# A change to a kernel

A Trainium2 kernel in Tile. Each change is traced through the code before it is run; then its result is given, and at the end why.

## The inputs

From the reference program:

~~~python
D_MODEL = 1024
BATCH = 1
SEQ = 256
DEPTH = 2
A_PAIRS = ((128, 1), (512, 4), (2048, 16))
A_GROUPS = len(A_PAIRS)
A_HEADS = 4
A_HEAD_DIM = 128
A_GROUP_WIDTH = A_HEADS * A_HEAD_DIM
A_QKV_WIDTH = A_GROUPS * A_GROUP_WIDTH
A_OUT = A_GROUP_WIDTH
A_BLOCK = 128
ROPE_THETA = 500000.0
ROT_DIM = A_HEAD_DIM // 4
B_HEAD_DIM = 128
B_HEADS = D_MODEL // B_HEAD_DIM
B_WIDTH = B_HEADS * B_HEAD_DIM
CONV_K = 4
CHUNK = 64
IN_WIDTHS = (A_QKV_WIDTH, A_QKV_WIDTH, A_QKV_WIDTH,
             3 * B_WIDTH,
             B_WIDTH,
             B_HEADS,
             B_HEADS,
             D_MODEL, D_MODEL)
N_IN = int(sum(IN_WIDTHS))
IN_SPLITS = [int(s) for s in np.cumsum(IN_WIDTHS)[:-1]]
D_FF = 2816
N_EXPERTS = 8
TOP_K = 2
D_EXPERT = 3584
N_DENSE = (DEPTH + 1) // 2
N_MOE = DEPTH // 2
DN_ALPHA = (2 * DEPTH) ** 0.25
DN_BETA = (8 * DEPTH) ** -0.25
LN_EPS = 1e-5
RMS_EPS = 1e-6
kernel_name = "hybrid_dilated_attn_gated_deltanet_moe_deepnorm"
~~~

The reference program's inputs, by name, type and shape:

~~~text
x: float32 [1, 256, 1024]
positions: int32 [1, 256]
w_in: float32 [2, 1024, 10768]
conv_w: float32 [2, 4, 3072]
a_log: float32 [2, 8]
dt_bias: float32 [2, 8]
dn_norm_w: float32 [2, 128]
w_branch_a: float32 [2, 512, 1024]
w_branch_b: float32 [2, 1024, 1024]
w_out: float32 [2, 1024, 1024]
ln1_g: float32 [2, 1024]
ln1_b: float32 [2, 1024]
ffn_w_gate: float32 [1, 1024, 2816]
ffn_w_up: float32 [1, 1024, 2816]
ffn_w_down: float32 [1, 2816, 1024]
router_w: float32 [1, 1024, 8]
moe_w_gate: float32 [1, 8, 1024, 3584]
moe_w_up: float32 [1, 8, 1024, 3584]
moe_w_down: float32 [1, 8, 3584, 1024]
ln2_g: float32 [2, 1024]
ln2_b: float32 [2, 1024]
~~~

## The kernel

This version passes the check below. Parts that the changes do not touch are left out, as marked.

~~~python
import math
from contextlib import ExitStack
import numpy as np
import concourse.bass as bass
import concourse.tile as tile
from concourse import mybir
F32 = mybir.dt.float32
F32R = mybir.dt.float32r
BF16 = mybir.dt.bfloat16
I32 = mybir.dt.int32
U32 = mybir.dt.uint32
AF = mybir.ActivationFunctionType
OP = mybir.AluOpType
AX = mybir.AxisListType
PSUM = bass.MemoryType.PSUM
P = 128
D = 1024
S = 256
DEPTH = 2
ALPHA = (2 * DEPTH) ** 0.25
LN_EPS = 1e-5
RMS_EPS = 1e-6
D_FF = 2816
NE = 8
D_EXP = 3584
RANKS = (0, 1, 5, 2, 6, 3, 7, 4)
NARROW = (1, 2, 3, 4)
NEG = -1.0e30
C_QB, C_Z, C_BA, C_GA, C_GB = 4608, 7680, 8704, 8720, 9744
INV_FREQ = (500000.0 ** (-np.arange(0, 32, 2, dtype=np.float64) / 32)).astype(np.float32)
def f32(ap):
    return ap.bitcast(F32)
def hlf(tiles):
    def f(k, t):
        x = tiles[k // 2][:, k % 2]
        return x[:, t * P:(t + 1) * P], x[:, S + t * P:S + (t + 1) * P]
    return f
def trunk_blocks():
    for l in range(DEPTH):
        def sq(key, c0, n=512):
            for kg in range(2):
                yield key + (kg,), "w_in", l, 4 * kg, 4, c0, n
# ... lines 43 to 68 left out
def moe_pieces(nm, c, j):
    first = 12 * c + {"mg": 0, "mu": 4, "md": 8}[nm] + 2 * j
    return first, first + 1
def lay_out(inputs):
    def piece(w, r0, c0, n):
        return w[..., r0 * P:(r0 + 2) * P, c0:c0 + n].reshape(w.shape[:-2] + (2, P, n)).swapaxes(-3, -2).reshape(
            w.shape[:-2] + (P, 2 * n))
# ... lines 76 to 87 left out
class Stream:
    def __init__(self, k, raw, spl):
        self.k, self.raw_cap, self.spl_cap = k, raw, spl
        self.subs = []
        self.key = {}
        self.raw = {}
        self.split = {}
        self.n_dma = 0
        self.n_split = 0
        self.retired = 0
        self.done_subs = set()
        self.share = False
    def caps(self, raw, spl):
        self.raw_cap, self.spl_cap = raw, spl
    def add(self, key, srcs, n, plain=False):
        first = len(self.subs)
        self.subs += [(src, n, plain) for src in srcs]
        self.key[key] = list(range(first, len(self.subs)))
    def dma_to(self, i):
        while self.n_dma <= min(i, len(self.subs) - 1):
            src, n, _ = self.subs[self.n_dma]
            if callable(src):
                src = src()
            t = self.k.k4([P, 2, 512], name="raw")
            self.k.nc.sync.dma_start(t[:, :, :n], src[:, :2 * n].rearrange("p (k n) -> p k n", k=2))
            self.raw[self.n_dma] = t
            self.n_dma += 1
# ... lines 115 to 140 left out
    def use(self, s):
        self.advance(s)
        return self.split[s]
    def retire(self, s):
        self.done_subs.add(s)
        del self.split[s]
        while self.retired in self.done_subs:
            self.done_subs.discard(self.retired)
            self.retired += 1
class Kern:
    def __init__(self, tc, A, out):
        self.tc, self.nc, self.A, self.out = tc, tc.nc, A, out
        self.chains = []
        self.fronts = []
        self.flags = set()
        self.unit = 0
    def add_chain(self, gen, name, gap=2, front=False):
        c = [gen, name, -100, gap]
        if front:
            self.fronts.append(c)
        else:
            self.chains.append(c)
    def step_chain(self, c):
        try:
            r = next(c[0])
        except StopIteration:
            (self.fronts if c in self.fronts else self.chains).remove(c)
            self.flags.add(c[1])
            return True
        if r is not None:
            return False
        c[2] = self.unit
        return True
# ... lines 174 to 186 left out
    def finish(self, names):
        guard = 0
        while not all(n in self.flags for n in names):
            self.unit += 1
            for c in list(self.fronts) + list(self.chains):
                self.step_chain(c)
            guard += 1
            assert guard < 10000, (names, [c[1] for c in self.chains])
    def run(self, gen, n=3):
        for _ in gen:
            self.tick(n)
    def traced(self):
        return self.nc.cur_bb.bb.instructions
    def as_written(self, first):
        last = {}
        for n, ins in enumerate(self.traced()):
            if ins.engine not in (mybir.EngineType.PE, mybir.EngineType.DVE, mybir.EngineType.Activation):
                continue
            if n >= first and ins.engine in last:
                self.tc.add_manual_dep(ins, last[ins.engine].name, mybir.DependencyInfo(
                    mybir.DependencyClass.NoSync, mybir.DependencyReason.DATA), reason="as written")
            last[ins.engine] = ins
    def k4(self, shape, dt=F32, name="k4"):
        return self.sp.tile(shape, dt, name=name, tag="k4", bufs=self.n4)
    def k2(self, shape, dt=F32, name="k2"):
        return self.sp.tile(shape, dt, name=name, tag="k2", bufs=self.n2)
    def xa(self, shape, name):
        return self.mp.tile(shape, F32, name=name, tag="xa", bufs=2)
    def acc(self, name="acc"):
        return self.pp.tile([P, 512], F32, name=name, tag="acc", bufs=4)
    def bg(self, name="bg"):
        return self.pp.tile([P, 512], F32, name=name, tag="bg", bufs=4)
    def small(self, shape, name, bufs=1, dt=F32):
        return self.mp.tile(shape, dt, name=name, tag=name, bufs=bufs)
    def transpose_hl(self, src_blocks, dst, k0, t):
        nc = self.nc
        n = len(src_blocks)
        ps = self.bg("tp")
        for j, b in enumerate(src_blocks):
            nc.tensor.transpose(ps[:, j * P:(j + 1) * P], b, self.ident)
        for j in range(0, n, 2):
            v = ps[:, j * P:(j + 2) * P].rearrange("p (k c) -> p k c", c=P)
            d = dst[(k0 + j) // 2]
            hi = d[:, :, t * P:(t + 1) * P]
            self.last_act = nc.scalar.copy(hi, v)
            self.last_dve = nc.vector.tensor_tensor(d[:, :, S + t * P:S + (t + 1) * P], v, f32(hi), op=OP.subtract)
    def hl(self, kb, name):
        return [self.k4([P, 2, 512], F32R, name=name) for _ in range(kb // 2)]
    def constants(self):
        nc, A = self.nc, self.A
        cp = self.cp
        jp = cp.tile([P, P], I32, name="jp")
        nc.gpsimd.iota(jp, pattern=[[1, P]], base=0, channel_multiplier=-1)
        self.ident = cp.tile([P, P], F32, name="ident")
        nc.vector.tensor_scalar(self.ident, jp[:, :P], 0.0, None, op0=OP.is_equal)
        self.ones = cp.tile([P, P], F32, name="ones")
        nc.vector.memset(self.ones, 1.0)
        self.jp = jp
    def constants2(self):
# ... lines 246 to 248 left out
        self.triU = cp.tile([P, P], F32, name="triU")
        nc.vector.tensor_scalar(self.triU, jp[:, :P], 0.0, None, op0=OP.is_ge)
        self.triS = cp.tile([P, P], BF16, name="triS")
        nc.vector.tensor_scalar(self.triS, jp[:, :P], 0.0, None, op0=OP.is_gt)
        self.ones16 = cp.tile([P, P], BF16, name="ones16")
        nc.vector.memset(self.ones16, 1.0)
        self.mbD = cp.tile([P, P], F32, name="mbD")
        nc.vector.tensor_scalar(self.mbD, jp[:, :P], 0.0, NEG, op0=OP.is_lt, op1=OP.mult)
        self.mhalf = cp.tile([P, 16], F32, name="mhalf")
        nc.vector.memset(self.mhalf, -0.5)
    def masks(self):
# ... lines 260 to 266 left out
        for g, dil in enumerate((1, 4, 16)):
            m = cp.tile([P, S], BF16, name=f"am{g}")
# ... lines 269 to 288 left out
        self.lmask = cp.tile([P, P], BF16, name="lm")
# ... lines 290 to 295 left out
    def rope_tables(self):
        nc, A = self.nc, self.A
# ... lines 298 to 321 left out
        self.cos2 = self.cp.tile([P, 2, 2, 16], F32, name="cos2")
        self.sin2 = self.cp.tile([P, 2, 2, 16], F32, name="sin2")
# ... lines 324 to 327 left out
    def behind(self, *ins):
        es = ExitStack()
        for i in ins:
            es.enter_context(self.tc.issue_after(i.ins))
        return es
    def x_parts(self, t):
        for h in range(2):
            with self.behind(*([self.last_act, self.last_dve] if h or t else [])):
                self.transpose_hl([self.x[t][:, (h * 4 + k) * P:(h * 4 + k + 1) * P] for k in range(4)], self.xhl, h * 4, t)
    def x_late(self):
        for _ in range(2):
            yield
        with self.behind(self.last_pe):
            self.x_parts(1)
    def start_up(self):
        with self.behind(self.last_act, self.last_dve):
            self.prep_layer_small(self.L)
        yield
        with self.behind(self.last_act, self.last_dve):
            self.rope_tables()
        for _ in self.masks():
            yield
    def plan(self):
        W, A = self.W, self.A
        first = 0
        for key, _, _, _, kb, _, n in trunk_blocks():
# ... lines 354 to 356 left out
        def piece(r, j):
            if r == 0:
                return A["moe"][0, j]
            def src():
                if r not in self.reg:
                    self.reg[r] = self.nc.values_load(self.eidi[0:1, r:r + 1], engines=(mybir.EngineType.SP,), min_val=0,
                                                      max_val=NE - 1)
                return A["moe"][bass.ds(self.reg[r], 1), j].rearrange("o p n -> (o p) n")
            return src
        def add(nm, r, c, j):
            W.add((nm, r, c, j), [piece(r, i) for i in moe_pieces(nm, c, j)], 512, nm == "md" and self.plain(r))
# ... lines 368 to 378 left out
    def plain(self, r):
        return r not in NARROW
    def gemm(self, keys, accs, x, first=True, last=True, tiles=(0, 1)):
        nc, W = self.nc, self.W
# ... lines 383 to 398 left out
        nc, W = self.nc, self.W
# ... lines 400 to 416 left out
    def hold(self, groups, accs, x, done, first=True):
        for r in self.gemm_hold(groups, accs, x, first):
            if r is None:
                self.tick()
            else:
                done(r)
    def load_layer_small(self, l, q):
        nc, A = self.nc, self.A
        L = {}
# ... lines 426 to 430 left out
        def bc(v, n):
            return bass.AP(tensor=v.tensor, offset=v.offset, ap=[[0, P], [1, n]])
# ... lines 433 to 438 left out
    def prep_layer_small(self, L):
        nc = self.nc
        L["w16p"] = self.narrow_parts(L["w16"], 16)
        ps = self.bg("cwT")
        nc.tensor.transpose(ps[:, :96], L["cw"], self.ident[:96, :96])
        L["cwT"] = self.small([P, 96], "cwT", 1)
        nc.scalar.copy(L["cwT"], ps[:, :96])
        nc.scalar.activation(L["al"][:, 0], L["al"][:, 0], AF.Exp)
# ... lines 447 to 463 left out
    def narrow_parts(self, w, n):
        nc = self.nc
        p = self.small([P, 8, 2 * n], f"wn{n}", 1, F32R)
        nc.scalar.copy(p[:, :, :n], w)
        nc.vector.tensor_tensor(p[:, :, n:], w, f32(p)[:, :, :n], op=OP.subtract)
        return p
    def beta_decay(self, L):
# ... lines 471 to 505 left out
        G = self.small([P, 2, 8], "G", 1)
# ... lines 507 to 511 left out
        nc.scalar.activation(ex, G, AF.Exp, scale=1.0)
# ... lines 513 to 515 left out
        nc, W = self.nc, self.W
# ... lines 517 to 543 left out
    def conv(self, L, half, part, b, cv):
# ... lines 545 to 547 left out
        y = self.mp.tile([P, S], F32, name="cy", tag="cy", bufs=3)
        th = self.mp.tile([P, S], F32, name="cth", tag="cth", bufs=3)
# ... lines 550 to 552 left out
        nc.scalar.activation(th, y, AF.Tanh, scale=0.5)
# ... lines 554 to 561 left out
    def wait(self, *names):
        while not all(n in self.flags for n in names):
            yield "wait"
    def stats(self, l, L, half):
        nc = self.nc
        yield from self.wait(*[("conv", l, half, p, b) for p in range(2) for b in range(4)], ("bd", l))
        H = [P, 4, P]
# ... lines 569 to 584 left out
        rs = self.small([P, 2, 2, 4], "rs", 2)
# ... lines 586 to 590 left out
        sc = self.small([P, 5, 2, 4], f"sc{half}", 1)
# ... lines 592 to 598 left out
    def pin(self, f, *a, **kw):
        return self.tc.keep_in_program_order(f(*a, **kw))
# ... lines 601 to 604 left out
        def blocks(t, h):
            return bass.AP(tensor=t.tensor, offset=t.offset + h * P, ap=[[n * 4 * P + n, P // n], [4 * P, n], [1, n]])
# ... lines 607 to 609 left out
        A, X, tmp = w[:64, 0], w[:64, 1], tmp[:64]
# ... lines 611 to 617 left out
        for _ in range(self.Y0):
# ... lines 619 to 629 left out
        for _ in range(self.Y1):
# ... lines 631 to 639 left out
        for _ in range(self.Y2):
            yield
    def delta(self, l, L, half, c):
# ... lines 643 to 647 left out
        sc, rs = L["sc", half], L["rs", half]
        H = [P, 4, P]
# ... lines 650 to 669 left out
        LT = self.k2(H, name="LT")
        AT = self.k2(H, name="AT")
# ... lines 672 to 688 left out
        E = self.k2(H, name="E")
# ... lines 690 to 817 left out
    def rope(self, x, L, l, g, part):
# ... lines 819 to 821 left out
        for t in range(2):
            xr = x[:, t].rearrange("p (h d) -> p h d", h=4)[:, :, :32].rearrange("p h (j i) -> p h j i", j=2)
            a = self.mp.tile(A4, F32, name="ra", tag="ra", bufs=2)
            b = self.mp.tile(A4, F32, name="rb", tag="rb", bufs=2)
# ... lines 826 to 840 left out
    def attention(self, l, L, g):
# ... lines 842 to 847 left out
        O = self.k4([P, 2, 512], name="O")
        pr = []
        for t in range(2):
            K = P * (t + 1)
# ... lines 852 to 892 left out
    def combine(self, l, L):
        nc = self.nc
        M = self.small([P, 2, 4], "cM", 1)
# ... lines 896 to 910 left out
        H = [P, 4, P]
# ... lines 912 to 924 left out
    def nat(self, keys, x):
        a = [self.acc("n0"), self.acc("n1")]
        yield from self.gemm(keys, a, x)
        return a
# ... lines 929 to 942 left out
    def gate_gemm(self, l, nm, f, L):
        nc = self.nc
        a = yield from self.nat([((nm, l, f, kg), 4 * kg) for kg in range(2)], hlf(self.xhl))
        for t in range(2):
            if f == 0:
                L[nm, t] = self.k4([P, D], name=nm)
            nc.scalar.activation(L[nm, t][:, f * 512:(f + 1) * 512], a[t], AF.Tanh, scale=0.5)
        yield
# ... lines 951 to 967 left out
    def merge_t(self, L, f, t):
        yield "later"
        if t == 0:
            self.mT += self.hl(4, "mT")
        self.transpose_hl([L["ga", t][:, (f * 4 + k) * P:(f * 4 + k + 1) * P] for k in range(4)], self.mT, f * 4, t)
    def norm_stats(self, t, eps):
        nc = self.nc
        x = self.x[t]
        st = self.small([P, 2, 6], "bnst", 2)
        for h in range(2):
            nc.vector.bn_stats(st[:, h], x[:, h * 512:(h + 1) * 512])
        mv = self.small([P, 4], "bnmv", 2)
        nc.vector.bn_aggr(mv[:, 0:2], st)
        nc.vector.tensor_scalar(mv[:, 2:3], mv[:, 1:2], eps, None, op0=OP.add)
        nc.gpsimd.tensor_tensor(mv[:, 3:4], mv[:, 2:3], self.mhalf[:, 0:1], op=OP.pow)
        return mv
    def layer_norm(self, t, eps, g, b, dst):
        nc = self.nc
        x = self.x[t]
        mv = self.norm_stats(t, eps)
        for h in range(2):
            s = slice(h * 512, (h + 1) * 512)
            nc.vector.scalar_tensor_tensor(x[:, s], x[:, s], mv[:, 0:1], g[:, s], op0=OP.subtract, op1=OP.mult)
            nc.vector.scalar_tensor_tensor(x[:, s], x[:, s], mv[:, 3:4], b[:, s], op0=OP.mult, op1=OP.add)
            self.transpose_hl([x[:, (h * 4 + k) * P:(h * 4 + k + 1) * P] for k in range(4)], dst, h * 4, t)
    def ln_params(self, which, l, q):
        out = []
        for s in "gb":
            t = self.k4([P, D], name="ln" + s)
            v = self.A[f"ln{which}_{s}"][l]
            q.dma_start(t, bass.AP(tensor=v.tensor, offset=v.offset, ap=[[0, P], [1, D]]))
            out.append(t)
        return out
    def layer(self, l):
        nc = self.nc
        L = self.L
# ... lines 1004 to 1011 left out
        if l == 0:
            self.add_chain(self.start_up(), ("start",), 3)
        self.W.caps(*self.CAP_MID)
        self.add_chain(self.beta_decay(L), ("bd", l), 2)
        for half in range(2):
# ... lines 1017 to 1025 left out
        for g in range(3):
            for part in range(1 if g == 0 else 0, 3):
                self.run(self.at_gemm(l, g, part, L))
            if g == 0:
                for f in range(2):
                    self.run(self.z_gemm(l, f, L))
        for nm in ("ga", "gb"):
            for f in range(2):
                self.run(self.gate_gemm(l, nm, f, L))
# ... lines 1035 to 1037 left out
        for f in range(2):
            self.run(self.branch(l, f, L))
        g1, b1 = self.ln_params(1, l, nc.gpsimd)
        self.x = self.load_x(l)
        self.W.caps(*(self.CAP_WO1 if l else self.CAP_WO))
        wa = {t: [self.acc("wo"), self.acc("wo")] for t in range(2)}
        self.finish([("mrg", l, f, t) for f in range(2) for t in range(2)])
        def done(t):
            if l and t == 0:
                self.W.caps(*self.CAP_MOE0)
            for f in range(2):
                xs = self.x[t][:, f * 512:(f + 1) * 512]
                nc.vector.scalar_tensor_tensor(xs, xs, 2.0 * ALPHA, wa[t][f], op0=OP.mult, op1=OP.add)
            self.layer_norm(t, 4 * LN_EPS, g1, b1, self.xhl)
        self.W.share = bool(l)
        self.hold([[(("wo", l, f, kg), 4 * kg) for kg in range(2)] for f in range(2)], wa, hlf(self.mT), done)
    def ffn(self):
# ... lines 1055 to 1058 left out
        for c in range(6):
# ... lines 1060 to 1065 left out
            def up(t, au):
                nc.vector.tensor_tensor(gs[t][:, :n], gs[t][:, :n], au[:, :n], op=OP.mult)
                self.add_chain(self.ffn_t(gs[t], ht, t), ("ffn", c, t), 1, front=True)
            if c == 0:
                a = {t: [self.acc("fg"), self.acc("fu")] for t in range(2)}
                def done(t):
                    nc.scalar.activation(gs[t][:, :n], a[t][0][:, :n], AF.Silu)
                    up(t, a[t][1])
                self.hold(kg_, a, xk, done)
                self.W.caps(*self.CAP_FFN)
            else:
                ag = [self.acc("fg0"), self.acc("fg1")]
                self.run(self.gemm(kg_[0], ag, xk))
                for t in range(2):
                    nc.scalar.activation(gs[t][:, :n], ag[t][:, :n], AF.Silu)
                au = [self.acc("fu0"), self.acc("fu1")]
                self.run(self.gemm(kg_[1], au, xk))
                for t in range(2):
                    up(t, au[t])
        acc = {t: [self.acc("fd"), self.acc("fd")] for t in range(2)}
        g2, b2 = self.ln_params(2, 0, nc.gpsimd)
        hk = hlf(hT)
        for kg in range(4):
            self.finish([("ffn", kg, t) for t in range(2)])
            for f in range(2):
                self.run(self.gemm([(("fd", kg, f), 4 * kg)], {t: acc[t][f] for t in range(2)}, hk, first=(kg == 0),
                                   last=False))
        self.finish([("ffn", kg, t) for kg in (4, 5) for t in range(2)])
        self.W.caps(*self.CAP_FD)
        def done(t):
            for f in range(2):
                xs = self.x[t][:, f * 512:(f + 1) * 512]
                nc.vector.scalar_tensor_tensor(xs, xs, ALPHA, acc[t][f], op0=OP.mult, op1=OP.add)
            self.layer_norm(t, LN_EPS, g2, b2, self.xhl)
            nc.gpsimd.dma_start(self.xd[t * P:(t + 1) * P, :], self.x[t])
        self.hold([[(("fd", kg, f), 4 * kg) for kg in (4, 5)] for f in range(2)], acc, hk, done, first=False)
    def ffn_t(self, g, ht, t):
        nc = self.nc
        yield "later"
        n = 2 * len(ht)
        ps = self.bg("tp")
        for j in range(n):
            nc.tensor.transpose(ps[:, j * P:(j + 1) * P], g[:, j * P:(j + 1) * P], self.ident)
        for j in range(len(ht)):
            v = ps[:, j * S:(j + 1) * S].rearrange("p (k c) -> p k c", c=P)
            hi = ht[j][:, :, t * P:(t + 1) * P]
            nc.scalar.copy(hi, v)
            nc.vector.tensor_tensor(ht[j][:, :, S + t * P:S + (t + 1) * P], v, f32(hi), op=OP.subtract)
    def route(self):
        nc = self.nc
# ... lines 1116 to 1120 left out
        self.ioP = cp.tile([P, P], F32, name="ioP")
        nc.gpsimd.iota(self.ioP, pattern=[[1, P]], base=0, channel_multiplier=0, allow_small_or_imprecise_dtypes=True)
        self.ioL = cp.tile([P, 2, 64], F32, name="ioL")
# ... lines 1124 to 1133 left out
        for t in range(2):
# ... lines 1135 to 1143 left out
            nc.scalar.copy(hi, self.x[t])
            nc.vector.tensor_tensor(lo, self.x[t], f32(hi), op=OP.subtract)
            self.xn[0].append(hi)
            self.xn[1].append(lo)
# ... lines 1148 to 1158 left out
        pw = self.small([P, 2, 2], "pw")
        nc.vector.tensor_tensor(pw[:, :, 1], mx[:, :, 1], mx[:, :, 0], op=OP.subtract)
        nc.scalar.activation(pw[:, :, 1], pw[:, :, 1], AF.Exp)
        nc.vector.tensor_scalar(pw[:, :, 0], pw[:, :, 1], 1.0, None, op0=OP.add)
# ... lines 1163 to 1165 left out
        for t in range(2):
            nc.vector.tensor_tensor(gt[:, t], sel[:, t], first[:, t], op=OP.subtract)
            nc.vector.tensor_scalar(gt[:, t], gt[:, t], pw[:, t, 1:2], None, op0=OP.mult)
            nc.vector.scalar_tensor_tensor(gt[:, t], first[:, t], pw[:, t, 0:1], gt[:, t], op0=OP.mult, op1=OP.add)
# ... lines 1170 to 1178 left out
        m8 = self.small([P, 2, 8, 8], "m8")
        row, col = lambda a: a[:, :, None].to_broadcast(E8), lambda a: a[:, None, :].to_broadcast(E8)
        nc.vector.tensor_tensor(m8[:, 0], col(cnt[:, 1]), row(cnt[:, 1]), op=OP.is_lt)
        nc.vector.tensor_reduce(cnt[:, 2], m8[:, 0], axis=AX.X, op=OP.add)
        rank = m8[:, 1]
        nc.vector.tensor_tensor(rank, row(io8), col(cnt[:, 2]), op=OP.is_equal)
        def by_rank(dst, v):
            nc.vector.tensor_tensor(m8[:, 0], rank, col(v), op=OP.mult)
            nc.vector.tensor_reduce(dst, m8[:, 0], axis=AX.X, op=OP.add)
# ... lines 1188 to 1204 left out
        nc.vector.tensor_reduce(self.cap, m8[:, 0], axis=AX.X, op=OP.add)
        nc.vector.tensor_tensor(cnt[:, 0], cnt[:, 0], self.cap, op=OP.subtract)
        nc.vector.tensor_reduce(cnt[:, 1, 0:1], cnt[:, 0], axis=AX.X, op=OP.max)
        nc.vector.tensor_scalar(cnt[:, 1, 0:1], cnt[:, 1, 0:1], 0.0, None, op0=OP.max)
# ... lines 1209 to 1212 left out
    def place(self, i):
        nc = self.nc
        self.Pt[i] = Pt = self.k2([P, 2, 2, P], F32R, name="Pt")
        for r in RANKS[max(2 * i - 1, 0):2 * i + 1]:
            for t in range(2):
                nar = r in NARROW
                nc.vector.tensor_scalar(Pt[:, t, 0 if nar else 1], self.ioL if nar else self.ioP, self.rk[:, t, r:r + 1],
                                        None, op0=OP.is_equal)
    def gather(self, i):
# ... lines 1222 to 1224 left out
        nar, wide = i > 0, i < 4
        c0, c1 = 0 if nar else P, 2 * P if wide else P
        ranks = RANKS[max(2 * i - 1, 0):2 * i + 1]
        for r in ranks:
            if r in NARROW:
                xn = self.xe[r] = self.k4([P, 8, P], F32R, name="xen")
            else:
                xw = self.xe[r] = [self.k4([P, 4, S], F32R, name="xe") for _ in range(2)]
        n = c1 - c0
        for d in range(8):
# ... lines 1235 to 1242 left out
            if i:
                yield from self.lag(6)
            if nar:
                nc.scalar.copy(xn[:, d].rearrange("p (j c) -> p j c", j=2), v[:, :, :64])
# ... lines 1247 to 1250 left out
    def slots(self, r):
        nc = self.nc
        i = (RANKS.index(r) + 1) // 2
        yield from self.wait(("route",))
        if i:
            yield from self.wait(("gather", i))
        if r != RANKS[0] and r != RANKS[1]:
            yield from self.wait(*[("scat", RANKS[RANKS.index(r) - 2], f) for f in range(2)])
        yield from self.take()
        ps = self.bg("PT")
        pe = f32(self.Pt[i])[:, :, 0 if r in NARROW else 1]
        for t in range(2):
            nc.tensor.transpose(ps[:, t * P:(t + 1) * P], pe[:, t], self.ident)
        for t in range(2):
            nc.tensor.matmul(ps[:, S:S + 8], lhsT=pe[:, t], rhs=self.gt[:, t], start=(t == 0), stop=(t == 1))
        yield from self.lag()
        PT = self.mp.tile([P, S], F32R, name="PT", tag="PT", bufs=2)
        gs = self.small([P, 1], "gs", 2)
# ... lines 1269 to 1272 left out
        yield
    def lag(self, n=None):
        for _ in range(self.LAG if n is None else n):
            yield "later"
    def take(self):
        while self.taken:
            yield "wait"
        self.taken = True
    def hidden(self, res, key):
        nc = self.nc
        nar = key[0] in NARROW
        m = 64 if nar else P
        def folded(a, dst):
            if not nar:
                return a
            nc.scalar.copy(dst[:64], a[64:])
            nc.vector.tensor_tensor(dst[:64], dst[:64], a[:64], op=OP.add)
            return dst[:64]
        yield from self.lag()
        g = self.k2([P, 512], name="mgs")
        a = folded(res["mg"], g)
        if nar:
            yield from self.lag(2)
        nc.scalar.activation(g[:m], a, AF.Silu)
        while "mu" not in res:
            yield "later"
        yield from self.lag()
        u = folded(res["mu"], self.k2([P, 512], name="mus") if nar else None)
        nc.vector.tensor_tensor(g[:m], g[:m], u, op=OP.mult)
        yield from self.hidden_t(g[:m], key)
    def hidden_t(self, h, key):
        nc = self.nc
        m = 64 if key[0] in NARROW else P
        yield from self.lag(3)
        ps = self.bg("ht")
        for j in range(4):
            o, cs = ps[:, j * m:(j + 1) * m], slice(j * P, (j + 1) * P)
            if isinstance(h, list):
                for t in range(2):
                    nc.tensor.matmul(o, lhsT=h[t][:, cs], rhs=f32(self.Pt[0])[:, t, 1], start=(t == 0), stop=(t == 1))
            else:
                nc.tensor.transpose(o, h[:, cs], self.ident[:m, :m])
        v = ps[:, :4 * m].rearrange("p (k c) -> p k c", c=m)
        yield from self.lag()
        if self.plain(key[0]):
            self.ht[key] = ht = self.k2([P, 4, P], name="htp")
            nc.scalar.copy(ht, v)
            return
        ht = self.k2([P, 4, P], F32R, name="htn")
        nc.scalar.copy(ht[:, :, :m], v)
        nc.vector.tensor_tensor(ht[:, :, m:], v, f32(ht)[:, :, :m], op=OP.subtract)
        self.ht[key] = ht
    def scatter(self, e, f, oe):
        nc = self.nc
        PT, gs = self.PT[e]
        yield from self.lag()
        hi = self.k2([P, 512], F32R, name="oh")
        lo = self.k2([P, 512], F32R, name="ol")
        nc.scalar.activation(hi, oe, AF.Copy, scale=gs)
        nc.vector.scalar_tensor_tensor(lo, oe, gs, f32(hi), op0=OP.mult, op1=OP.subtract)
        self.flags.add(("oh", e, f))
        yield
        for t in range(2):
            yield from self.take()
            ps = self.bg("sc")
            nc.tensor.matmul(ps, lhsT=PT[:, t * P:(t + 1) * P], rhs=hi, start=True, stop=False)
            nc.tensor.matmul(ps, lhsT=PT[:, t * P:(t + 1) * P], rhs=lo, start=False, stop=True)
            yield from self.lag()
            ys = self.x[t][:, f * 512:(f + 1) * 512]
            nc.vector.tensor_tensor(ys, ys, ps, op=OP.add)
            self.taken = False
            yield
    def down(self, r, c, fs=(0, 1)):
        if c == 0:
            i = RANKS.index(r)
            if i and fs[0] == 0:
                self.finish([("oh", RANKS[i - 1], f) for f in range(2)])
            if fs[0] == 0:
                self.oe = {}
            for f in fs:
                self.oe[f] = self.bg("oe")
        self.finish([("ht", r, c)])
        ht = self.ht[r, c]
        for f in fs:
            keys, ends = [(("md", r, c, f), 0)], dict(first=(c == 0), last=(c == 6))
            if r in NARROW:
                yield from self.packed(keys, self.oe[f], lambda k: ht[:, k], **ends)
            else:
                yield from self.unsplit(keys, self.oe[f], lambda k: ht[:, k], **ends)
            if c == 6:
                self.add_chain(self.scatter(r, f, self.oe[f]), ("scat", r, f), 1)
    def packed(self, keys, o, x, first=True, last=True):
        nc, W = self.nc, self.W
        subs = [(s, k0) for key, k0 in keys for k0, s in zip(range(k0, 99, 2), W.key[key])]
        for i, (s, k0) in enumerate(subs):
            hi, lo, kb, n = W.use(s)
            for kk in range(kb):
                end = i == len(subs) - 1 and kk == kb - 1
                nc.tensor.matmul(o, lhsT=x(k0 + kk), rhs=hi[:, kk], start=first and i == 0 and kk == 0, stop=False)
                nc.tensor.matmul(o, lhsT=x(k0 + kk), rhs=lo[:, kk], start=False, stop=last and end)
                if kk == kb - 1:
                    W.retire(s)
                yield
    def unsplit(self, keys, o, x, first=True, last=True):
        nc, W = self.nc, self.W
        subs = [(s, k0) for key, k0 in keys for k0, s in zip(range(k0, 99, 2), W.key[key])]
        for i, (s, k0) in enumerate(subs):
            w, _, kb, n = W.use(s)
            for kk in range(kb):
                end = i == len(subs) - 1 and kk == kb - 1
                nc.tensor.matmul(o, lhsT=x(k0 + kk), rhs=w[:, kk], start=first and i == 0 and kk == 0, stop=last and end)
                if kk == kb - 1:
                    W.retire(s)
                yield
    def expert(self, r, c, nm):
        a = self.acc(nm)
        keys = [((nm, r, c, kg), 4 * kg) for kg in range(2)]
        x = self.xe[r]
        if r in NARROW:
            yield from self.packed(keys, a, lambda k: x[:, k])
        else:
            yield from self.gemm(keys, {0: a}, lambda k, t: (x[k // 4][:, k % 4, :P], x[k // 4][:, k % 4, P:]), tiles=(0,))
        return a
    def dense(self):
        nc = self.nc
        xk = hlf(self.xhl)
        keys = [[((nm, 0, 0, kg), 4 * kg) for kg in range(2)] for nm in ("mg", "mu")]
        g = [self.k2([P, 512], name="mgd") for _ in range(2)]
        a = {t: [self.acc("mg")] for t in range(2)}
        def done(t):
            nc.scalar.activation(g[t], a[t][0], AF.Tanh, scale=0.5)
            nc.vector.scalar_tensor_tensor(g[t], g[t], 1.0, a[t][0], op0=OP.add, op1=OP.mult)
        self.hold(keys[:1], a, xk, done)
        self.W.share = False
        self.W.caps(*self.CAP_MOE)
        b = [self.acc("mu") for _ in range(2)]
        self.run(self.gemm(keys[1], b, xk))
        for t in range(2):
            nc.vector.scalar_tensor_tensor(g[t], g[t], 0.5, b[t], op0=OP.mult, op1=OP.mult)
        self.finish([("route",)])
        self.add_chain(self.hidden_t(g, (0, 0)), ("ht", 0, 0), 1, front=True)
    def moe(self):
        nc = self.nc
        self.Pt, self.xe, self.PT, self.ht = {}, {}, {}, {}
        self.taken = False
        self.add_chain(self.route(), ("route",), 1)
        self.dense()
        first = len(self.traced())
        for i, r in enumerate(RANKS):
            self.add_chain(self.slots(r), ("slots", r), 1)
            for c in range(0 if i else 1, 7):
                if i % 2 == 0 and c == 2 and i < NE - 1:
                    self.add_chain(self.gather(i // 2 + 1), ("gather", i // 2 + 1), 1)
                if c == 0 and i % 2 == 1:
                    self.finish([("gather", i // 2 + 1)])
                res = {}
                def go(nm):
                    res[nm] = yield from self.expert(r, c, nm)
                self.run(go("mg"))
                self.add_chain(self.hidden(res, (r, c)), ("ht", r, c), 1, front=True)
                self.run(go("mu"))
                if i:
                    self.run(self.down(RANKS[i - 1], c))
        for f in range(2):
            for c in range(7):
                self.run(self.down(RANKS[-1], c, (f,)))
        self.finish([("scat", r, f) for r in range(NE) for f in range(2)])
        self.as_written(first)
        self.overflow()
        g2, b2 = self.ln_params(2, 1, nc.sync)
        self.last_norm(g2, b2)
    def last_norm(self, g, b):
        nc = self.nc
        mv = [self.norm_stats(t, LN_EPS) for t in range(2)]
        for t in range(2):
            x = self.x[t]
            nb = self.small([P, 1], "nb", 2)
            nc.vector.scalar_tensor_tensor(nb, mv[t][:, 0:1], -1.0, mv[t][:, 3:4], op0=OP.mult, op1=OP.mult)
            for h in range(2):
                s = slice(h * 512, (h + 1) * 512)
                nc.scalar.activation(x[:, s], x[:, s], AF.Identity, bias=nb, scale=mv[t][:, 3:4])
                nc.vector.tensor_tensor(x[:, s], x[:, s], g[:, s], op=OP.mult)
                (nc.vector if h else nc.gpsimd).tensor_tensor(x[:, s], x[:, s], b[:, s], op=OP.add)
                nc.sync.dma_start(self.out[0, t * P:(t + 1) * P, s], x[:, s])
    def overflow(self):
        tc, nc, A = self.tc, self.nc, self.A
        n = nc.values_load(self.cnti[0:1, 0:1], min_val=0, max_val=S)
        rk = self.small([P, 2, 8], "rk2")
        gt = self.small([P, 2, 8], "gt2")
        tm = self.small([P, 2, 2, 8], "rt2")
        nc.vector.tensor_tensor(rk, self.rk0, self.cap[:, None, :].to_broadcast([P, 2, 8]), op=OP.subtract)
        nc.vector.tensor_copy(gt, self.gt0)
        with tc.If(n > 0):
            with tc.For_i(0, NE, 1) as e:
                def load(nm, c, half):
                    ts = [self.k4([P, 2, 512], name="raw") for _ in range(2)]
                    for j, t in zip(moe_pieces(nm, c, half), ts):
                        nc.sync.dma_start(t, A["moe"][bass.ds(e, 1), j].rearrange("o p (k n) -> p (o k) n", k=2))
                    return ts
                p2 = self.k4([P, 2, P], name="p2")
                for t in range(2):
                    nc.vector.tensor_scalar(p2[:, t], self.ioP, rk[:, t, 0:1], None, op0=OP.is_equal)
                ps = self.bg("PT")
                for t in range(2):
                    nc.tensor.transpose(ps[:, t * P:(t + 1) * P], p2[:, t], self.ident)
                for t in range(2):
                    nc.tensor.matmul(ps[:, S:S + 1], lhsT=p2[:, t], rhs=gt[:, t, 0:1], start=(t == 0), stop=(t == 1))
                pt = self.k4([P, S + 1], name="pt2")
                nc.vector.tensor_copy(pt, ps[:, :S + 1])
                xe = self.k4([P, 8, P], name="xe2")
                for d in range(8):
                    ps = self.bg("xe")
                    for j in range(2):
                        for t in range(2):
                            nc.tensor.matmul(ps[:, :P], lhsT=f32(self.xn[j][t])[:, d * P:(d + 1) * P], rhs=p2[:, t],
                                             start=(j == 0 and t == 0), stop=(j == 1 and t == 1))
                    nc.vector.tensor_copy(xe[:, d], ps[:, :P])
                oe = [self.bg("oe"), self.bg("oe")]
                for c in range(7):
                    a = {}
                    for nm in ("mg", "mu"):
                        a[nm] = self.acc(nm)
                        for kg in range(2):
                            wt = load(nm, c, kg)
# ... lines 1497 to 1503 left out
                    for j in range(4):
                        nc.tensor.transpose(ps[:, j * P:(j + 1) * P], g[:, j * P:(j + 1) * P], self.ident)
                    ht = self.k2([P, 4, P], name="ht2")
                    nc.scalar.copy(ht, ps.rearrange("p (k c) -> p k c", c=P))
                    for f in range(2):
                        wt = load("md", c, f)
                        for kk in range(4):
                            nc.tensor.matmul(oe[f], lhsT=ht[:, kk], rhs=wt[kk // 2][:, kk % 2], start=(c == 0 and kk == 0),
                                             stop=(c == 6 and kk == 3))
                for f in range(2):
                    o = self.k2([P, 512], name="o2")
                    nc.vector.tensor_scalar(o, oe[f], pt[:, S:S + 1], None, op0=OP.mult)
                    for t in range(2):
                        ps = self.bg("sc")
                        nc.tensor.matmul(ps, lhsT=pt[:, t * P:(t + 1) * P], rhs=o, start=True, stop=True)
                        ys = self.x[t][:, f * 512:(f + 1) * 512]
                        nc.vector.tensor_tensor(ys, ys, ps, op=OP.add)
                for j, v in enumerate((rk, gt)):
                    nc.vector.tensor_copy(tm[:, j], v)
                    nc.vector.tensor_copy(v[:, :, 0:7], tm[:, j, :, 1:8])
    def load_x(self, l):
        x = [self.xa([P, D], f"x{t}") for t in range(2)]
        for t in range(2):
            src = self.A["x"][0] if l == 0 else self.xd
            self.nc.gpsimd.dma_start(x[t], src[t * P:(t + 1) * P, :])
        return x
    def build(self):
        tc, nc, A = self.tc, self.nc, self.A
        self.n4, self.n2 = 36, 16
        self.Y0, self.YK, self.Y1, self.Y2 = 2, 3, 4, 3
        self.CAP_MID = (6, 4)
        self.CAP_WO = (6, 9)
        self.CAP_FFN = (8, 5)
        self.CAP_FD = (6, 7)
        self.CAP_WO1 = (9, 10)
        self.CAP_MOE0 = (12, 5)
        self.CAP_MOE = (14, 5)
        self.LAG = 9
        with ExitStack() as es:
            self.cp = es.enter_context(tc.tile_pool(name="consts", bufs=1))
            self.mp = es.enter_context(tc.tile_pool(name="misc", bufs=1))
            self.pp = es.enter_context(tc.tile_pool(name="psum", bufs=1, space=PSUM))
            xd = es.enter_context(tc.tile_pool(name="xd", bufs=1, space=bass.MemoryType.DRAM))
            self.xd = xd.tile([S, D], F32, name="xd")
            hc = [(h, c) for h in range(2) for c in range(2)]
            self.lx = {k: xd.tile([P, 4 * P], F32, name=f"lx{k[0]}{k[1]}") for k in hc}
            self.dx = {k: xd.tile([P, 4 * P], F32, name=f"dx{k[0]}{k[1]}") for k in hc}
            self.sp = es.enter_context(tc.tile_pool(name="slots", bufs=1))
            self.W = Stream(self, 6, 6)
            self.plan()
            self.x = [self.xa([P, D], f"x{t}") for t in range(2)]
            for h in range(2):
                nc.sync.dma_start(self.x[0][:, h * 512:(h + 1) * 512], A["x"][0, :P, h * 512:(h + 1) * 512])
            self.W.dma_to(1)
            nc.sync.dma_start(self.x[1], A["x"][0, P:, :])
            self.W.dma_to(3)
            self.L = self.load_layer_small(0, nc.sync)
            self.pos = self.small([P, 2], "pos", 1, I32)
            with nc.allow_non_contiguous_dma(reason="positions"):
                nc.sync.dma_start(self.pos, A["positions"][0].rearrange("(t p) -> p t", p=P))
            self.xhl = self.hl(8, "xhl")
            self.bT = [None, None]
            self.constants()
            self.x_parts(0)
            self.constants2()
# ... lines 1569 to 1573 left out
_INS = ["x", "positions", "conv_w", "a_log", "dt_bias", "dn_norm_w", "ln1_g", "ln1_b", "router_w", "ln2_g", "ln2_b"]
def kernel(**inputs):
# ... lines 1576 to 1582 left out
    for name in _INS + ["w_ba", "trunk", "moe"]:
        a = np.ascontiguousarray(inputs[name])
        arrays["in_" + name] = a
        aps[name] = nc.dram_tensor("in_" + name, a.shape, mybir.dt.from_np(a.dtype), kind="ExternalInput").ap()
    out = nc.dram_tensor("out_x", (1, S, D), F32, kind="ExternalOutput").ap()
    with tile.TileContext(nc) as tc:
        Kern(tc, aps, out).build()
    r = run_bass_kernel_spmd(nc, [arrays], core_ids=[0])
    return r.results[0]["out_x"]
~~~

## The check

Each version is built for the chip and then run in the instruction-level simulator with its race detector on. The run must end, and the outputs must be finite and agree with the reference within bounds. A version can fail by a data race, a semaphore race, a deadlock, NaN or inf, wrong values, a read of memory that it has not written, or a refusal by the build. The simulator fills memory that was never written with NaN and refuses most reads of bytes that still belong to an earlier tile. Tile gives a tile its slot at its first write; tiles of one tag take their slots in the order in which the code first writes them, while other ready work may be reordered; a deadlock over slots is found when the kernel is built.

## Change 1, to the kernel above

~~~diff
--- before.py
+++ after.py
@@ -1331,6 +1331,8 @@
         nc.scalar.activation(hi, oe, AF.Copy, scale=gs)
         nc.vector.scalar_tensor_tensor(lo, oe, gs, f32(hi), op0=OP.mult, op1=OP.subtract)
         self.flags.add(("oh", e, f))
+        if e == RANKS[-1] and f == 0:
+            yield from self.lag(6)
         yield
         for t in range(2):
             yield from self.take()
@@ -1415,6 +1417,9 @@
         nc = self.nc
         self.Pt, self.xe, self.PT, self.ht = {}, {}, {}, {}
         self.taken = False
+        rows = self.mp.tile([P, S], F32, name="lnrow", tag="cy", bufs=3)
+        for j, s in enumerate("gb"):
+            nc.gpsimd.dma_start(rows[4 * j:4 * j + 4], self.A[f"ln2_{s}"][1].rearrange("(r n) -> r n", r=4))
         self.add_chain(self.route(), ("route",), 1)
         self.dense()
         first = len(self.traced())
@@ -1426,6 +1431,8 @@
                 if c == 0 and i % 2 == 1:
                     self.finish([("gather", i // 2 + 1)])
                 res = {}
+                if (i, c) == (NE - 1, 6):
+                    self.W.caps(*self.CAP_END[0])
                 def go(nm):
                     res[nm] = yield from self.expert(r, c, nm)
                 self.run(go("mg"))
@@ -1433,26 +1440,44 @@
                 self.run(go("mu"))
                 if i:
                     self.run(self.down(RANKS[i - 1], c))
+        self.W.caps(*self.CAP_END[1])
         for f in range(2):
             for c in range(7):
                 self.run(self.down(RANKS[-1], c, (f,)))
         self.finish([("scat", r, f) for r in range(NE) for f in range(2)])
         self.as_written(first)
         self.overflow()
-        g2, b2 = self.ln_params(2, 1, nc.sync)
-        self.last_norm(g2, b2)
-    def last_norm(self, g, b):
-        nc = self.nc
-        mv = [self.norm_stats(t, LN_EPS) for t in range(2)]
-        for t in range(2):
-            x = self.x[t]
-            nb = self.small([P, 1], "nb", 2)
-            nc.vector.scalar_tensor_tensor(nb, mv[t][:, 0:1], -1.0, mv[t][:, 3:4], op0=OP.mult, op1=OP.mult)
-            for h in range(2):
-                s = slice(h * 512, (h + 1) * 512)
-                nc.scalar.activation(x[:, s], x[:, s], AF.Identity, bias=nb, scale=mv[t][:, 3:4])
-                nc.vector.tensor_tensor(x[:, s], x[:, s], g[:, s], op=OP.mult)
-                (nc.vector if h else nc.gpsimd).tensor_tensor(x[:, s], x[:, s], b[:, s], op=OP.add)
+        self.last_norm(rows)
+    def last_norm(self, rows):
+        nc = self.nc
+        sc = [self.acc("lng") for _ in range(2)] + [self.acc("lnb") for _ in range(2)]
+        for r in range(8):
+            nc.tensor.matmul(sc[r // 2][:, r % 2 * S:(r % 2 + 1) * S], lhsT=self.ident[:8, r:r + 1].to_broadcast([8, P]),
+                             rhs=rows[:8], start=True, stop=True)
+        st = self.small([P, 2, 2], "lnst")
+        nm = self.small([P, 4], "lnnm")
+        junk = self.k2([P, 512], name="lnj")
+        h_ = [slice(h * 512, (h + 1) * 512) for h in range(2)]
+        x = self.x[1]
+        for h, s in enumerate(h_):
+            nc.scalar.activation(junk, x[:, s], AF.Identity, accum_out=st[:, 0, h:h + 1])
+        mv = self.norm_stats(0, LN_EPS)
+        nc.vector.tensor_tensor(nm[:, 0:1], st[:, 0, 0:1], st[:, 0, 1:2], op=OP.add)
+        nc.vector.tensor_scalar(nm[:, 0:1], nm[:, 0:1], 1.0 / D, None, op0=OP.mult)
+        nc.vector.tensor_scalar(nm[:, 1:2], nm[:, 0:1], -1.0, None, op0=OP.mult)
+        for h, s in enumerate(h_):
+            nc.scalar.activation(junk, x[:, s], AF.Square, bias=nm[:, 1:2], accum_out=st[:, 1, h:h + 1])
+        rs = [mv[:, 3:4], nm[:, 3:4]]
+        for t in range(2):
+            x, mean = self.x[t], (mv if t == 0 else nm)[:, 0:1]
+            for h, s in enumerate(h_):
+                nc.vector.scalar_tensor_tensor(x[:, s], x[:, s], mean, sc[h], op0=OP.subtract, op1=OP.mult)
+            if t == 1:
+                nc.vector.tensor_tensor(nm[:, 2:3], st[:, 1, 0:1], st[:, 1, 1:2], op=OP.add)
+                nc.vector.tensor_scalar(nm[:, 2:3], nm[:, 2:3], 1.0 / D, LN_EPS, op0=OP.mult, op1=OP.add)
+                nc.gpsimd.tensor_tensor(nm[:, 3:4], nm[:, 2:3], self.mhalf[:, 0:1], op=OP.pow)
+            for h, s in enumerate(h_):
+                nc.vector.scalar_tensor_tensor(x[:, s], x[:, s], rs[t], sc[2 + h], op0=OP.mult, op1=OP.add)
                 nc.sync.dma_start(self.out[0, t * P:(t + 1) * P, s], x[:, s])
     def overflow(self):
         tc, nc, A = self.tc, self.nc, self.A
@@ -1538,6 +1563,7 @@
         self.CAP_WO1 = (9, 10)
         self.CAP_MOE0 = (12, 5)
         self.CAP_MOE = (14, 5)
+        self.CAP_END = ((8, 5), (6, 8))
         self.LAG = 9
         with ExitStack() as es:
             self.cp = es.enter_context(tc.tile_pool(name="consts", bufs=1))
~~~

### Trace

1. The hunks, in order.
- `scatter`: for e = RANKS[-1] = 4 and f = 0, six more "later" yields after the `("oh", e, f)` flag. Trace order only; tags "bg", "k2".
- `moe` head: new tile `rows` [128, 256] fp32 in tag "cy" (bufs 3); two GpSimd DMAs into partitions 0:4 and 4:8.
- `moe` loop: `W.caps(8, 5)` at (i, c) = (7, 6), and `W.caps(6, 8)` before the last `down` loops; tag "k4" lookahead.
- `ln_params(2, 1, nc.sync)` removed: two "k4" tiles and two sync DMAs go.
- `last_norm` rewritten: four "acc" PSUM tiles `sc`, eight matmuls, small tiles `lnst` and `lnnm`, `junk` in "k2", ScalarE statistics for t = 1, DVE operations with a PSUM second input.
- `build`: `CAP_END = ((8, 5), (6, 8))`.

2. Does `rows` hold the right data before it is read? `ln2_g[1]` has 1024 values; `"(r n) -> r n", r=4` gives [4, 256]. j = 0 writes partitions 0 to 3 with g, j = 1 writes partitions 4 to 7 with b. Both sides are fp32, so no cast. The only reader is `rhs=rows[:8]`, exactly the written partitions. Partitions 8 to 127 stay unwritten and unread.

3. Does the "cy" slot come free? The other user printed is `y` in `conv`, [128, 256] fp32, 1 KiB, the same size, so the tag does not grow. `rows` is traced after the layer's `conv` tiles and lives until `last_norm`, across the `If` and `For_i` of `overflow`. No printed line in `moe`, `overflow` or `last_norm` takes a "cy" tile. Parts of `route` and `gather` are left out; if they use "cy", two slots remain. The readers of earlier `y` tiles do not depend on `rows`, so no cycle forms in the printed lines.

4. What do the eight matmuls compute? lhsT is `ident[:8, r:r+1]` broadcast to [8, 128]: K = 8, M = 128, entry [k, m] is 1 only for k = r. So out[m, n] = rows[r, n] on all 128 partitions.
- r = 0: `sc[0][:, 0:256]` = g[0:256]. r = 1: `sc[0][:, 256:512]` = g[256:512].
- r = 3: `sc[1][:, 256:512]` = g[768:1024]. r = 4: `sc[2][:, 0:256]` = b[0:256].
- r = 7: `sc[3][:, 256:512]` = b[768:1024].
Thus `sc[h]` is g over `h_[h]` and `sc[2 + h]` is b over `h_[h]`, which is how the last loop pairs them.

5. Two `start=True` matmuls share each bank. The Trainium skill, "PSUM — Partial Sum Buffer", states that a first matmul clears the written-bits of the bank and not its data, and that unwritten bytes of the region stay readable. Each group is a single matmul and nothing accumulates afterwards, so columns 0:256 survive the second start. All eight use the row tile at partition 0, so the cross-row-tile hazard does not arise.

6. Are the matmul operands legal? Both start at partition 0 and are fp32; N = 256 fits a bank. The partition dim of lhsT steps one row; the free dim has step 0 and count 128. The Trainium skill does not say whether a zero free step is accepted on the stationary operand. The printed kernel uses `to_broadcast` only on DVE operands. This point stays open as a possible refusal.

7. Is "acc" deep enough? bufs = 4 and all four are taken by `sc`. The last earlier users are the `a[nm]` tiles inside `overflow`'s loop and the expert accumulators, whose readers are traced before `last_norm`. `norm_stats` takes no PSUM tile. The four `sc` tiles are first written in order 0 to 3, and none waits for another to be released. The count is exactly met.

8. Statistics for t = 1. `accum_out=st[:, 0, h:h+1]` writes the sum of each half, h = 0 and 1. `nm[:, 0]` = (sum0 + sum1) / 1024, the mean; `nm[:, 1]` is its negative. `Square` with `bias=nm[:, 1:2]` gives (x − mean)², summed into `st[:, 1, 0:2]`. Then `nm[:, 2]` = sum / 1024 + eps, and `nm[:, 3]` = that to the power −0.5 on GpSimd, SBUF operands only. All four columns of `st` and of `nm` are written ahead of their reads. Whether `accum_out` starts from zero per instruction is a builder matter that the Trainium skill does not state; the code reads as one sum per call.

9. Is `x[1]` overwritten before `Square` reads it? The two `Square` activations are traced before the t loop, and the in-place DVE write of `x[1][:, s]` at t = 1 is traced later, so Tile records a write-after-read edge. `rs[1] = nm[:, 3:4]` is only a view when the list is built; its write is traced at t = 1 ahead of the second h loop. `junk` is written four times on ScalarE and never read; those write-after-write edges are Tile's to order.

10. The normalisation. First (x − mean)·g, then ·rstd + b, which equals (x − mean)·rstd·g + b, the old result. For t = 0, `mv[:, 0:1]` and `mv[:, 3:4]` come from `norm_stats(0, ...)`. Each `scalar_tensor_tensor` has one PSUM tensor input, one SBUF input and an SBUF pointer scalar starting at partition 0. Only DVE reads the banks, after the PE writes. The four output DMAs cover t = 0, 1 and h = 0, 1, as before.

11. The extra lag in `scatter`. It sits before `take()`, so `self.taken` is not held during it, and the flag `("oh", 4, 0)` is already set. `step_chain` only delays the chain by six calls; `finish` of all "scat" names drives it to the end. `hi` and `lo` stay live in "k2" (16 slots) a little longer, beside seven `ht` tiles of rank 4 and the `hi`, `lo` of f = 1: 11 in the printed lines, plus `Pt` tiles already consumed. In "bg", `oe[0]` is released after its two readers, leaving `oe[1]` and one "sc" at a time under `take`. The two f scatters add into disjoint halves of `x[t]`.

12. The caps. Before: 14 + 5 = 19. After: 8 + 5 = 13, then 6 + 8 = 14. Rank 4 is in NARROW, so its "md" pieces are split. If a split piece takes two "k4" tiles, the old peak is 14 + 10 = 24 and the new one 6 + 16 = 22; (6, 9) already runs as CAP_WO. `advance` is left out, so the effect of lowering the raw cap below what is already fetched cannot be traced. `dma_to` only fetches forward and does nothing when it is already ahead.

13. The removed `ln_params` call took two "k4" slots and two DMAs whose only readers were the old `last_norm` lines. No other access leaned on those waits. New small tiles add 16 bytes each before padding, and `nb` goes.

14. Weighing. No printed line gives a certain fault: indices, banks, slot counts and arithmetic close. The riskiest new access is the pair of `start=True` matmuls into one `sc` bank read later by DVE, closed by `start=True, stop=True` on disjoint column slices. Open points, in order of meeting: refusal of the broadcast lhsT, a slot deadlock from the new caps, the accumulator start. The forecast is a pass.

Verdict before the run: it passes the check (chance of passing: 77 in 100).

### Result

The version passed the check. It also gave the right result on a Trainium2 chip.

## Why change 1 passed

A near version deadlocked:

~~~text
DeadlockException: Deadlock detected!
Tile p2_17782 (needed by I-17769, BassTileConditionalBlock from kernel.py::1483) is waiting for a slot of tag 'k4' of pool 'slots' (bufs=36); only 6 of that tag's slots are held (by lnb_17676, lng_17674, xnh_9687, xnh_9728, xnl_9688, xnl_9729), but this control-flow block can't start until as many are free as its body uses.
If the tiles on a line above must be live at the same time, raise bufs= for their tag or give some of them another tag.
  line 1607, in kernel: with tile.TileContext(nc) as tc:
~~~

From that version to this one (the hunks that bear on the fault; 3 others are left out):

~~~diff
--- before.py
+++ after.py
@@ -1418,4 +1418,7 @@
         self.Pt, self.xe, self.PT, self.ht = {}, {}, {}, {}
         self.taken = False
+        rows = self.mp.tile([P, S], F32, name="lnrow", tag="cy", bufs=3)
+        for j, s in enumerate("gb"):
+            nc.gpsimd.dma_start(rows[4 * j:4 * j + 4], self.A[f"ln2_{s}"][1].rearrange("(r n) -> r n", r=4))
         self.add_chain(self.route(), ("route",), 1)
         self.dense()
@@ -1436,16 +1441,18 @@
                 if i:
                     self.run(self.down(RANKS[i - 1], c))
-        self.W.caps(*self.CAP_END)
+        self.W.caps(*self.CAP_END[1])
         for f in range(2):
             for c in range(7):
-                if (f, c) == (1, 2):
-                    g2, b2 = self.ln_params(2, 1, nc.gpsimd)
                 self.run(self.down(RANKS[-1], c, (f,)))
         self.finish([("scat", r, f) for r in range(NE) for f in range(2)])
         self.as_written(first)
         self.overflow()
-        self.last_norm(g2, b2)
-    def last_norm(self, g, b):
-        nc = self.nc
+        self.last_norm(rows)
+    def last_norm(self, rows):
+        nc = self.nc
+        sc = [self.acc("lng") for _ in range(2)] + [self.acc("lnb") for _ in range(2)]
+        for r in range(8):
+            nc.tensor.matmul(sc[r // 2][:, r % 2 * S:(r % 2 + 1) * S], lhsT=self.ident[:8, r:r + 1].to_broadcast([8, P]),
+                             rhs=rows[:8], start=True, stop=True)
         st = self.small([P, 2, 2], "lnst")
         nm = self.small([P, 4], "lnnm")
~~~

The easiest place to break was the "k4" slot count at the `tc.If(n > 0)` block of `overflow`. The deciding rule comes from the message: a control-flow block cannot start until enough slots of the tag are free for its body.

The near version called `self.ln_params(2, 1, nc.gpsimd)` at `(f, c) == (1, 2)`, before `overflow()`, while the readers are in `last_norm` after it. So `lng_17674` and `lnb_17676` held two "k4" slots across the block, beside four `xnh`/`xnl` tiles that the body likely reads as `self.xn`: 6 of 36 held, 30 free, too few for the block, and `p2_17782` waited. Those two tiles release only after the block, hence the cycle. The original kernel was protected by calling `ln_params` after `self.overflow()`.

This version prefetches into `rows`, allocated with `tag="cy"`, so no parameter tile holds "k4" across the block. The broadcast goes through `sc`, four "acc" tiles (bufs 4) first written after `overflow()`. The two `start=True` matmuls per bank are safe because, by the Trainium skill, "PSUM — Partial Sum Buffer", a first matmul clears written-bits and not data. How many "k4" slots the body needs is not printed. No run is shown of the near version with only its `CAP_END` lines changed, but the message lists no weight-stream tile among the six held.

The trace in hindsight. Steps 3, 5 and 7 carried the pass: `rows` lives across `overflow` in "cy", and the "acc" count is met exactly after it. The trace never tested the "k4" count at the conditional block, and step 14 ranked the shared bank as riskiest; the near run points at tag choice for a tile live across `If`. Step 12 rested on left-out `advance` and a guess of two tiles per split piece; step 3 rested partly on left-out `route` and `gather`. The result settles the three open points: the zero-step lhsT was accepted and correct on the chip, the new caps built, and `accum_out` gave one sum per call here.

To carry over. When a load is moved ahead of a `tc.If` block and read after it by work that depends on the block, check which tag the tile holds and whether the block's body draws on that tag: the block needs enough slots free before it starts, and the prefetched tile cannot release until the block ends.
